# A change to a kernel

A Trainium2 kernel in raw Bass. Each change is traced through the code before it is run; then its result is given, and at the end why.

## The inputs

From the reference program:

~~~python
D_MODEL = 1024
BATCH = 1
SEQ = 256
DEPTH = 1
HEAD_DIM = 64
A_HEADS = 8
DIL_PATTERNS = ((128, 1), (512, 4), (2048, 16))
DIL_BLOCK = 128
B_HEADS = 8
B_KV_HEADS = 2
B_GROUP = B_HEADS // B_KV_HEADS
CMP_LEN = 32
CMP_STRIDE = 16
CMP_HIDDEN = 128
SEL_BLOCK = 64
SEL_TOPN = 16
SEL_Q_CHUNK = 64
CMP_OVERLAP = (1.0, 2.0, 2.0, 2.0, 1.0)
WIN_LEN = 512
WIN_BLOCK = 128
N_BRANCH = 3
REL_BUCKETS = 32
REL_MAX_DIST = 2048
N_HEADS_TOTAL = A_HEADS + B_HEADS
FFN_HIDDEN = ((-(-8 * D_MODEL // 3)) + 255) // 256 * 256
RMS_EPS = 1e-6
A_WIDTH = A_HEADS * HEAD_DIM
B_WIDTH = B_HEADS * HEAD_DIM
KV_WIDTH = B_KV_HEADS * HEAD_DIM
GATE_WIDTH = B_HEADS * N_BRANCH
IN_SPLITS = (A_WIDTH, A_WIDTH, A_WIDTH, B_WIDTH, KV_WIDTH, KV_WIDTH, KV_WIDTH, KV_WIDTH, KV_WIDTH, KV_WIDTH, GATE_WIDTH)
IN_WIDTH = sum(IN_SPLITS)
SCALE = HEAD_DIM ** -0.5
DEPTH_2 = 2
GRID_W = 64
CTX_LEN = 256
ATT_HEADS = 8
ATT_HEAD_DIM = 64
ATT_QK_DIM = ATT_HEADS * 2 * ATT_HEAD_DIM
Q_BLOCK = 128
def setup_inputs(seed=0):
    out = dict(first_inputs(seed))
    for name, value in second_inputs(seed + 1).items():
        if name != "x":
            out[name + "_2"] = value
    return out
def setup_inputs(seed=0):
    import zlib
    import numpy as np
    out = dict(_drawn_inputs(seed))
    spreads = {}
    factors = {'norm1_g': 6.628,
     'rel_bias': 3.438,
     'cmp_k_b1': 8.0,
     'cmp_v_b1': 8.0,
     'norm2_g': 3.781,
     'norm_f_g': 2.703,
     'norm_mix_g_2': 3.022,
     'conv_b_2': 8.0,
     'ssd_d_2': 8.0,
     'ssd_norm_g_2': 5.019,
     'lambda_q1_2': 3.237,
     'lambda_k1_2': 8.0,
     'lambda_q2_2': 6.235,
     'lambda_k2_2': 7.09,
     'attn_subln_g_2': 6.591}
    for name, (base, spread) in spreads.items():
        noise = np.random.default_rng([zlib.crc32(name.encode()), seed]).standard_normal(out[name].shape)
        drawn = base * np.exp(spread * noise) if base else spread * noise
        out[name] = jnp.asarray(drawn.astype(out[name].dtype))
    for name, factor in factors.items():
        out[name] = (out[name] * factor).astype(out[name].dtype)
    return out
~~~

## The kernel

This version passes the check below. Parts that the changes do not touch are left out, as marked.

~~~python
import math
from contextlib import ExitStack
import numpy as np
import concourse.bass as bass
from concourse import mybir
S = 256
T = 512
D = 1024
P = 128
KC = D // P
HD = 64
NEG = -1.0e30
# ... lines 13 to 19 left out
SSD_Z = 3 * QKV
SSD_X = SSD_Z + DI
SSD_B = SSD_X + DI
SSD_C = SSD_B + 1024
SSD_DT = SSD_C + 1024
GATE_A = SSD_DT + 64
GATE_S = GATE_A + D
SLOTS = 12
SKIPPED = "skipped"
LINE = 383
C_ID, C_UP, C_LO, C_ONE, C_PERM = 0, 128, 256, 384, 512
C_COS, C_SIN, C_CMP, C_SEL, C_STK = 640, 896, 1152, 1182, 1186
C_END = 1218
PARAM_ROWS = {
    "norm1_g": (0, 0), "norm2_g": (0, 8), "norm_f_g": (0, 16), "mix0": (0, 24), "mix1": (0, 32),
    "mlp0": (0, 40), "mlp1": (0, 48), "final": (0, 56), "ssdg0": (0, 64), "ssdg1": (0, 80),
    "c": (0, 96), "cctx": (0, 104), "subln0": (0, 112), "subln1": (0, 113), "kb1": (0, 114), "vb1": (0, 115),
    "ada0": (1, 0), "ada1": (1, 48),
    "cwA0": (2, 0), "cwB0": (3, 0), "cb0": (3, 64), "cwA1": (4, 0), "cwB1": (5, 0), "cb1": (5, 64),
}
PARAM_SIZE = [116, 96, 96, 96, 96, 96]
GEMMS = {"wout1": 8, "ffn1": 2 * FC1, "down1": 8}
for _l in range(2):
    GEMMS |= {f"wout2{_l}": 8, f"f1{_l}": 32, f"f2{_l}": 8}
BARRIERS = {"wout1": 3}
SEGMENTS = {"wout1": 1, "down1": 2, "wout20": 2, "f20": 2, "wout21": 1, "f21": 0}
ALONE = {"wout20": 2, "f20": 2, "f21": 2}
NORMS = {"wout1": 0, "down1": 1, "wout20": 2, "f20": 3, "wout21": 4, "f21": 5}
MID = {("ffn1", 8): (0, 2), ("down1", 2): (0, 4), ("wout20", 0): (0, 8), ("f10", 2): (1, 0), ("f10", 5): (1, 2),
       ("f10", 6): (1, 4), ("wout21", 0): (1, 8)}
def parts_of(pair):
    return [(pair[0], pair[1] + k, j) for k in range(2) for j in range(4)]
BESIDE = {}
for _ph, _steps, _parts in (("ffn1", range(1, 17, 2), parts_of((0, 2))), ("ffn1", (17, 19, 21), parts_of((0, 4))[:3]),
                            ("down1", range(5), parts_of((0, 4))[3:]), ("merge0", range(8), parts_of((0, 8))),
                            ("f10", range(24), parts_of((1, 0)) + parts_of((1, 2)) + parts_of((1, 4))),
                            ("merge1", range(8), parts_of((1, 8)))):
    for _s, _part in zip(_steps, _parts):
        BESIDE[_ph, _s] = _part
SUMMED = sorted(MID.values())
def conditions(pair):
    return 1 if pair[0] == 1 and pair[1] >= 4 else 2
GAP = {"wout1": (0, 0), "down1": (0, 6), "wout20": (0, 10), "f20": (1, 6), "wout21": (1, 10)}
QUICK = [(x, p, b) for p in range(4) for x in ("ga", "gs", "so", "ao") if p or x in ("so", "ao")
         for b in range(1 + (x == "so"))]
QUICK += [("wout20", n, 0) for n in range(1, 4)]
F10 = len(QUICK)
QUICK += [("f10", n, 0) for n in range(1, 16)] + [("f20", n, b) for n in range(4) for b in range(4)]
F20 = F10 + 15
END20 = len(QUICK) - 1
QUICK += [("f11", n, 0) for n in range(1, 16)] + [("f21", n, b) for n in range(4) for b in range(4)]
F11, F21, END21 = END20 + 1, END20 + 16, len(QUICK) - 1
LAST_BLOCK = {"so": 1, "f20": 3, "f21": 3}
def quick_keys(j):
    ph, n, b = QUICK[j]
    if ph in ("f20", "f21"):
        pair = [(ph, n, 4 * k + b) for k in range(2)]
    elif ph in ("f10", "f11", "wout20"):
        pair = [(ph, n // 2, 2 * (n % 2) + k) for k in range(2)]
    else:
        pair = [("merge", 0, 2 * n + k, ph + str(b) * (ph == "so")) for k in range(2)]
    return pair + [(ph + "sums", n, b, k) for k in range(2)]
def quick_first(j):
    return QUICK[j][2] == 0
def quick_last(j):
    return QUICK[j][2] == LAST_BLOCK.get(QUICK[j][0], 0)
def quick_group(j):
    return sum(quick_first(i) for i in range(j + 1)) - 1
GROUPS = quick_group(len(QUICK) - 1) + 1
def quick_banks(g):
    ph, n, _ = next(QUICK[j] for j in range(len(QUICK)) if quick_group(j) == g)
    if ph == "f21":
        return [4, 5, 5, 7]
    if ph in ("wout20", "f11"):
        start = 4 * (n - 1) + (2 if ph == "f11" else 0)
    else:
        start = 4 * (g - (quick_group(END20) if ph in ("f10", "f20") else 0)) + 2
    return [2 + (start + k) % 6 for k in range(4)]
def quick_half(j):
    return P if j >= F11 else S
# ... lines 100 to 106 stand in the diff
    bank = quick_banks(g)[k]
    for earlier in range(g - 1, -1, -1):
        if bank in quick_banks(earlier):
            return 3 * earlier + max(n for b, n in zip(quick_banks(earlier), (1, 1, 2, 3)) if b == bank)
    return 0
def tokens_of(j):
    ph, n, b = QUICK[j]
    of = {"ga": "xn", "gs": "xn", "f10": "xn2", "f11": "xn3"}.get(ph, ph)
    return of, 0 if ph in ("wout20", "f10", "f11", "f20", "f21") else n, b
TOKEN_SUMS = []
for _j in range(len(QUICK)):
    if tokens_of(_j) not in [_job[:3] for _job in TOKEN_SUMS]:
        TOKEN_SUMS.append((*tokens_of(_j), _j))
def sums_job(j):
    return [job[:3] for job in TOKEN_SUMS].index(tokens_of(j))
def sums_again(k):
    of, n, b, _ = TOKEN_SUMS[k]
    return any(job[0] == of and job[2] == b for job in TOKEN_SUMS[:k])
def sums_before(k):
    return sum(3 if sums_again(i) else 4 for i in range(k))
FWD = [2, 3, 0, 1]
BWD = [3, 2, 1, 0]
FRONT = ("x0", "x1", "B", "C", "z0", "z1")
def early_z(l, g):
    return l == 0 and g > 0
def front_order(l, g):
    return (0, 1, 4, 2, 3, 5) if early_z(l, g) else range(6)
YORDER = ([2, 3, 0, 1], [0, 1])
JOBS = ["A0", "B0", "A1", "B1", "A2", "B2", "B3", "A3"]
STEPS = [("A0",), ("C",)]
for _j in JOBS[1:]:
    STEPS += [(_j,)] if _j[0] == "A" else [(_j, 1), (_j, 0)]
FIRST = ("A0q", "A0k", "A0v", "pos")
FILL = {0: (("c0", "c1"), ("B01", "par0", "B23", "mlp", "Bk", "hid", "Bv", "cmp")),
        1: (("A1q",), ()), 2: ((), ("A1k",)), 3: (("A1v",), ("h0",)), 4: (("A2q",), ()), 5: (("A2k",), ()), 6: (("A2v",), ("h1",)),
        7: (("h2", "h3"), ("par1",)), 8: (("A3q",), ("h4",)), 9: (("A3k",), ("h5",)), 10: (("A3v",), ("h6",)),
        11: (("h7", "par2"), ("par3", "par4", "par5"))}
EARLY = {12: (8, 4), 13: (4, 6), 14: (4, 0)}
PIECES = list(FIRST) + [x for k in sorted(FILL) for part in FILL[k] for x in part]
LAST_OF = {"A0k": "A0q", "A1k": "A1q", "A2k": "A2q", "A3k": "A3q"}
WIDE = {"A0v": ((0, 1024, P), (P, 2816, 24)), "C": ((0, 2048, S),), "BQ0": ((0, 1536, S),), "BQ1": ((0, 1792, S),),
        "BS": ((0, 2304, S),), "BV": ((0, 2560, S),)}
MIXER = ["A0q", "A0k"] + list(WIDE) + [f"A{_i}{_t}" for _i in (1, 2, 3) for _t in "qkv"]
def state_parts(l):
    parts = []
    for i, ch in enumerate(YORDER[l]):
        for d, order in enumerate((FWD, BWD)):
            if order.index(ch):
                parts.append((i, d, order.index(ch)))
    return parts
def t5_buckets(dist):
    large = 16 + (np.log(np.maximum(dist, 1).astype(np.float32) / np.float32(16))
                  / math.log(2048 / 16) * 16).astype(np.int32)
    return np.where(dist < 16, dist, np.minimum(large, 31))
def constants():
    c = np.zeros((P, C_END), np.float32)
    p = np.arange(P)
    c[:, C_ID:C_ID + P] = np.eye(P)
    c[:, C_UP:C_UP + P] = p[:, None] <= p[None]
    c[:, C_LO:C_LO + P] = p[:, None] >= p[None]
    c[:, C_ONE:C_ONE + P] = 1.0
    inv = np.float32(10000.0) ** (-np.arange(16, dtype=np.float32) / 16)
    t = np.arange(S)
    ang = np.concatenate([(t // 64).astype(np.float32)[:, None] * inv, (t % 64).astype(np.float32)[:, None] * inv], 1)
    c[:, C_COS:C_COS + S] = np.cos(ang).T[p % 32]
    c[:, C_SIN:C_SIN + S] = np.sin(ang).T[p % 32] * np.where(p % 64 < 32, 1.0, -1.0)[:, None]
    for qt in range(2):
        ends = np.arange(15) * 16 + 31
        c[:, C_CMP + 15 * qt:C_CMP + 15 * qt + 15] = np.where(ends[None] <= (p + 128 * qt)[:, None], 0.0, NEG)
    for m in range(4):
        c[m::32, C_SEL + m] = 1.0
    c[:, C_STK:C_STK + 32] = p[:, None] % 32 == np.arange(32)[None]
    dist = np.arange(LINE) - 127
    hot = (t5_buckets(np.maximum(dist, 0))[None] == np.arange(32)[:, None]).astype(np.float32)
    times = (dist <= 128).astype(int) + (dist % 4 == 0) + (dist % 16 == 0)
    dilated = np.where((dist >= 0) & (times > 0), np.log(np.maximum(times, 1)), NEG)
    causal = np.where(dist >= 0, 0.0, NEG)
    lines = np.concatenate([np.tile(dilated, (8, 1)), np.tile(causal, (8, 1))]).astype(np.float32)
    return {"const": c, "onehot": hot, "lines": lines}
def span(at, n):
# ... lines 187 to 189 left out
def weight_tiles(a):
# ... lines 191 to 237 left out
    for l in range(2):
# ... lines 239 to 250 left out
        if l == 0:
# ... lines 252 to 255 left out
            for j, (x, n, b) in enumerate(QUICK[:F10]):
# ... lines 257 to 282 left out
        for i in range(8):
            for t in range(4):
                col((f"f1{l}", i, t), m1, (4 * i + t) * P)
                beside(f"f1{l}", 4 * i + t)
                if t % 2 and i + t > 1:
                    tiles += [(key, []) for key in quick_keys((F10, F11)[l] + 2 * i + t // 2 - 1)[2:]]
# ... lines 289 to 297 left out
def build(nc, a, out):
# ... lines 299 to 311 left out
    with ctx:
# ... lines 313 to 425 left out
        q_s, q_v, q_t, q_p1, q_p2, q_p7, q_rel = (
            sem(f"quick_{x}") for x in ("weights_summed", "weights_summed_by_vector", "tokens_summed", "first_kept", "second", "seventh", "read"))
# ... lines 428 to 482 left out
        def kept_at(j):
            ph, n, _ = QUICK[j]
# ... lines 485 to 536 left out
        def _(pool):
# ... lines 538 to 554 left out
            row("final", vec(a["final_norm_g_2"]))
# ... lines 556 to 588 left out
            for l in range(2):
# ... lines 590 to 639 left out
                for j in (range(F11) if l == 0 else range(F11, END21 + 1)):
                    if by_vector(j):
# ... lines 642 to 660 left out
        def _(act):
# ... lines 662 to 828 left out
            for l in range(2):
# ... lines 830 to 1005 left out
                def first_kept(j):
                    act.wait_ge(q_p2, j + 1)
                    if QUICK[j][0] in ("ga", "gs", "so", "ao") and QUICK[j][1]:
                        act.wait_ge(m_free, 2 * QUICK[j][1])
                    if QUICK[j][0] == "wout20":
# ... lines 1011 to 1020 left out
                if l == 0:
                    for j in range(F10 - 3):
                        if quick_last(j):
                            first_kept(j)
                        if QUICK[j][0] in ("ga", "gs"):
# ... lines 1026 to 1038 left out
                for n in range(1, 16):
                    j = (F10, F11)[l] + n - 1
# ... lines 1041 to 1059 left out
        def _(pe):
# ... lines 1061 to 1409 left out
            def quick(j):
                ph, n, b = QUICK[j]
# ... lines 1412 to 1417 left out
                H, l = quick_half(j), int(j >= F11)
# ... lines 1419 to 1436 left out
                if j in (F10 + 1, F11 + 1):
# ... lines 1438 to 1444 left out
                if j in (F10, F11):
                    pe.wait_ge(g_free, 4 + g_before[f1] + 2)
                pe.wait_ge(q_v if by_vector(j) else q_s, weights_made(j))
# ... lines 1448 to 1471 left out
            for l in range(2):
# ... lines 1473 to 1816 left out
                for j in range((F10, F11)[l], (END20, END21)[l] + 1):
                    quick(j)
                    ph, n, b = QUICK[j]
# ... lines 1820 to 1829 left out
        def _(dve):
# ... lines 1831 to 2066 left out
            def residual(ph, times, n, n_tok, gate, l=0):
# ... lines 2068 to 2070 left out
                for i in range(times):
                    for t in range(n):
# ... lines 2073 to 2089 left out
                        if ph == "f21":
                            dve.drain()
                            V.tensor_scalar(xnT[:, c, S:T], hT[:, c, 0:S], prm("final", k=c), None, ALU.mult)\
# ... lines 2093 to 2112 left out
            for l in range(2):
# ... lines 2114 to 2249 left out
                    dve.drain()
                    carried(g, 2)
                    if l == 0:
                        masked(g, 2)
                        masked(g, 3)
                    elif not more:
                        masked(g, 1)
                    if more:
                        conv(g + 1, 2)
                        conv(g + 1, 3)
                    if not more:
                        rope(0)
                    R("skip", 2 * g + 2)
                    R("gated", 2 * g + 2)
                    for t in range(2):
                        R("ychunk", n_ch * (g + 1))
                        y = yz[:, 2 * g + t, 0:nt]
                        V.tensor_tensor(y, y, PS[2 + t][:, 0:nt], ALU.add)
                    dve.drain()
                    for t in range(2):
                        y = yz[:, 2 * g + t, 0:nt]
                        V.tensor_tensor(y, y, zs[:, g % 2, t, 0:nt], ALU.mult).then_inc(ssd["y1"], 1)
                dve.wait_ge(cs_out, 16 * (l + 1))
                name = f"att{l}"
                nq = nt // P
                us = units[name]
                def tokens_summed(k):
                    b11, b12, b21, b22, t1, t2, t4 = quarters(k)
                    if sums_again(k):
                        V.tensor_tensor(t2, b12, b11, ALU.add).then_inc(q_t, 1)
                        dve.drain()
                        V.tensor_tensor(t1, b22, t2, ALU.subtract).then_inc(q_t, 1)
                        yield
                        V.tensor_tensor(t4, b21, t2, ALU.subtract).then_inc(q_t, 1)
                        return
                    V.tensor_tensor(t1, b12, b11, ALU.subtract).then_inc(q_t, 1)
                    dve.drain()
                    yield
                    V.tensor_tensor(t2, b22, t1, ALU.subtract).then_inc(q_t, 1)
                    dve.drain()
                    yield
                    V.tensor_tensor(t4, b21, t2, ALU.subtract).then_inc(q_t, 1)
                    yield
                    V.tensor_tensor(b12, b22, b12, ALU.subtract).then_inc(q_t, 1)
                def all_summed(k):
                    for _ in tokens_summed(k):
                        pass
                def used(j):
                    made(dve, quick_keys(j)[3])
                def gained(c, m, part, gate, H):
                    h = hT[:, c, m * H:m * H + H]
                    return V.scalar_tensor_tensor(out=h, in0=part, scalar=modc[:, l, gate + c, 0 if l else m:1 if l else m + 1],
                                                  in1=h, op0=ALU.mult, op1=ALU.add)
                def combined(j, gate=None):
                    g, n, H, at = quick_group(j), QUICK[j][1], quick_half(j), third_at(j)
                    bank_a, bank_d, bank_c, bank_b = quick_banks(g)
                    whole = kept_at(j)
                    c11, both, c22 = whole[:, 0:H], whole[:, H:3 * H], whole[:, 3 * H:4 * H]
                    u4u3 = both.rearrange("p (a n) -> p a n", a=2)
                    dve.wait_ge(q_p1, g + 1)
                    made(dve, quick_keys(j)[0])
                    if bank_d == bank_c:
                        dve.wait_ge(q_p7, j + 1)
                    V.tensor_tensor(c22, c11, PS[bank_d][:, 0:H], ALU.add)
                    V.tensor_tensor(c11, c11, PS[bank_a][:, H:2 * H], ALU.add).then_inc(q_rel, 1)
                    dve.wait_ge(q_p7, j + 1)
                    dve.drain()
                    V.tensor_tensor(u4u3, c22.unsqueeze(1).to_broadcast([P, 2, H]),
                                    PS[bank_c][:, at:at + 2 * H].rearrange("p (a n) -> p a n", a=2), ALU.add)
                    dve.drain()
                    V.tensor_tensor(c22, both[:, H:2 * H], PS[bank_c][:, at:at + H], ALU.add).then_inc(q_rel, 1)
                    if gate is not None:
                        gained(2 * n, 0, c11, gate, H)
                        dve.drain()
                        gained(2 * n + 1, 1, c22, gate, H)
                    used(j)
                    dve.drain()
                    V.tensor_tensor(both, both, PS[bank_b][:, 0:2 * H], ALU.add).then_inc(q_rel, 1)
                    if gate is not None:
                        dve.drain()
                        gained(2 * n, 1, both[:, 0:H], gate, H).then_inc(g_free, 1)
                        gained(2 * n + 1, 0, both[:, H:2 * H], gate, H).then_inc(g_free, 1)
                def weights_summed(j):
                    if j > len(QUICK) - 1 or not by_vector(j):
                        return
                    wa, wb, w1, w2 = quick_weights(dve, j)
                    V.tensor_tensor(w1[:, 0:4, :], wb[:, 0:4, :], wb[:, 4:8, :], ALU.add)
                    dve.drain()
                    V.tensor_tensor(wb[:, 0:4, :], wa[:, 0:4, :], wb[:, 0:4, :], ALU.subtract)
                    V.tensor_tensor(w1[:, 4:8, :], w1[:, 0:4, :], wa[:, 0:4, :], ALU.subtract)
                    dve.drain()
                    V.tensor_tensor(w2[:, 0:4, :], wa[:, 4:8, :], w1[:, 4:8, :], ALU.subtract).then_inc(q_v, 1)
                first_token_sums = tokens_summed(0)
                def out_of(s):
                    h, qt = us[s][0:2]
                    dve.wait_ge(u_pv["att"], 32 * l + s + 1)
                    V.tensor_scalar(otm[:, qt, h, :], PS[7][:, qt * P:(qt + 1) * P], cola[:, s % 4, 4:5], None, ALU.mult)\
                        .then_inc(u_out["att"], 1)
                for s, (h, qt, k0, nk) in enumerate(us):
                    c = cola[:, s % 4, :]
                    dve.wait_ge(u_sc["att"], 32 * l + s + 1)
                    V.tensor_reduce(c[:, 0:2], PSA[:, 2 * (s % 2):2 * (s % 2) + 2, 0:nk], AX.X, ALU.max, negate=True)\
                        .then_inc(u_mx["att"], 1)
                    if h < 7 and qt == nq - 1 and l == 0:
                        rope(h + 1)
                    dve.wait_ge(u_ex["att"], 64 * l + 2 * s + 2)
                    V.reciprocal(c[:, 4:6], c[:, 2:4])
                    dve.drain()
                    V.scalar_tensor_tensor(out=c[:, 6:7], in0=c[:, 2:3], scalar=c[:, 5:6], in1=small[:, 20 + l:21 + l],
                                           op0=ALU.mult, op1=ALU.mult)
                    dve.drain()
                    V.scalar_tensor_tensor(out=Pa[:, s % 2, 0, 0:nk], in0=Pa[:, s % 2, 1, 0:nk], scalar=c[:, 6:7],
                                           in1=Pa[:, s % 2, 0, 0:nk], op0=ALU.mult, op1=ALU.add).then_inc(u_pn["att"], 1)
                    if s == 0:
                        dve.wait_ge(ssd_sum, l + 1)
                        V.tensor_scalar(ssq[:, 0:nt], PS[6][:, 0:nt], 1.0 / DI, EPS, ALU.mult, ALU.add).then_inc(ssd_ms, 1)
                    if h < 7 and qt == nq - 1 and l == 1:
                        rope(h + 1)
                    if s:
                        out_of(s - 1)
                    if l == 0 and 20 <= s < 24:
                        next(first_token_sums, None)
                out_of(len(us) - 1)
                dve.wait_ge(o_sq, 32 * l + len(us))
                V.tensor_scalar(oss[:, 0:nq, :], oss[:, 0:nq, :], 1.0 / P, EPS, ALU.mult, ALU.add).then_inc(o_ms, 1)
                dve.wait_ge(o_rt, l + 1)
                V.reciprocal(oss[:, 0:nq, :], oss[:, 0:nq, :])
                dve.drain()
                for qt in range(nq):
                    V.tensor_tensor(otm[:, qt, :, :], otm[:, qt, :, :], oss[:, qt, :].unsqueeze(2).to_broadcast([P, 8, P]),
                                    ALU.mult).then_inc(o_nm, 1)
                for qt in range(nq):
                    for half in range(2):
                        dve.wait_ge(o_tr, 8 * l + 2 * qt + half + 1)
                        V.tensor_scalar(attT[:, 4 * half:4 * half + 4, qt * P:(qt + 1) * P],
                                        PS[2 * (qt % 2) + half][:, :].rearrange("p (h q) -> p h q", h=4),
                                        small[:, 24 + l:25 + l], None, ALU.mult).then_inc(o_kept, 1)
                dve.wait_ge(ssd_rt, l + 1)
                V.reciprocal(ssq[:, 0:nt], ssq[:, 0:nt])
                dve.drain()
                if l == 0:
                    for k in (1, 2):
                        all_summed(k)
                    sums("merge0", 0)
                    for j in range(F10 - 3):
                        ph, p, b = QUICK[j]
                        pair = mT[:, 2 * p:2 * p + 2, :]
                        halves = lambda v: v.rearrange("p (a n) -> p a n", a=2)
                        if ph == "so" and b == 0 and p:
                            sums("merge0", 2 * p)
                        if ph == "ao":
                            sums("merge0", 2 * p + 1)
                        k = sums_job(j) + 1
                        if 3 <= k < len(TOKEN_SUMS) and TOKEN_SUMS[k][0] in ("so", "ao", "xn") and TOKEN_SUMS[k][3] == j + 1:
                            used(TOKEN_SUMS[k - 1][3] - 1)
                            all_summed(k)
                        if quick_last(j):
                            combined(j)
                        if ph == "so" and b == 1:
                            dve.wait_ge(m_sig, 4 * p + 4)
                            V.tensor_tensor(halves(kept7[1]), halves(kept7[1]), ssq[:, :].unsqueeze(1).to_broadcast([P, 2, T]),
                                            ALU.mult)
                            dve.drain()
                            V.tensor_tensor(pair, pair, halves(kept7[1]), ALU.mult)
                        if ph == "ao":
                            dve.drain()
                            V.tensor_tensor(kept_at(j), kept_at(j), kept7[0], ALU.mult)
                            dve.drain()
                            V.tensor_tensor(pair, pair, halves(kept_at(j)), ALU.add).then_inc(m_free, 2)
                    k = sums_job(F10 - 1)
                    dve.drain()
                    last_sums_of_wout = tokens_summed(k)
                    for _ in range(3):
                        next(last_sums_of_wout)
                    dve.wait_ge(h_ready, 1)
                    for t in range(2):
                        made(dve, ("wout20", 0, t))
                        if t:
                            for _ in last_sums_of_wout:
                                pass
                        for m, lo, hi in segments(T):
                            last = gained(t, m, PS[6 + t][:, lo:hi], 16, S)
                        last.then_inc(g_free, 1)
                    for j in range(F10 - 3, F10):
                        n = QUICK[j][1]
                        summed("wout20", 2 * n - 2, T)
                        summed("wout20", 2 * n - 1, T)
                        if n == 2:
                            adds(*MID["wout20", 0])
                        combined(j, 16)
                    normed("wout20", T, lambda c, m: acol[:, 1, c, m:m + 1])
                else:
                    for i in range(8):
                        dve.wait_ge(m_sig, 16 * l + 2 * i + 2)
                        V.tensor_tensor(mg[:, i % 2, 1, 0:nt], mg[:, i % 2, 1, 0:nt], ssq[:, 0:nt], ALU.mult)
                        made(dve, ("merge", l, i, "so1"))
                        V.tensor_tensor(mg[:, i % 2, 0, 0:nt], mg[:, i % 2, 0, 0:nt], PS[2 * (i % 2)][:, 0:nt], ALU.mult)
                        dve.drain()
                        V.tensor_tensor(mg[:, i % 2, 1, 0:nt], mg[:, i % 2, 1, 0:nt], PS[2 * (i % 2) + 1][:, 0:nt], ALU.mult)\
                            .then_inc(m_done, 1)
                        dve.drain()
                        V.tensor_tensor(mT[:, i, 0:nt], mg[:, i % 2, 0, 0:nt], mg[:, i % 2, 1, 0:nt],
                                        ALU.add).then_inc(m_free, 1)
                        sums(f"merge{l}", i)
                    residual(f"wout2{l}", 2, 4, nt, 16, l)
                    normed(f"wout2{l}", nt, lambda c, m: acol[:, 1, c, m:m + 1])
                f1, f2, first1, first2, final = (("f10", "f20", F10, F20, END20), ("f11", "f21", F11, F21, END21))[l]
                dve.wait_ge(n_sh, 8 * NORMS[f"wout2{l}"])
                k = sums_job(first1)
                sums_of_tokens = tokens_summed(k)
                for _ in range(3):
                    next(sums_of_tokens)
                sums(f1, 0)
                made(dve, (f1, 0, 1))
                for _ in sums_of_tokens:
                    pass
                adds(*GAP[f"wout2{l}"])
                sums(f1, 1)
                weights_summed(first1)
                k = sums_job(first2)
                for j in range(first1, final + 1):
                    ph, n, b = QUICK[j]
                    weights_summed(j + 1)
                    if ph == f1:
                        sums(f1, 2 * n)
                        sums(f1, 2 * n + 1)
                        if n % 2 == 0:
                            between(f1, n // 2 - 1)
                    if ph == f1 and n in (13, 15):
                        dve.wait_ge(g_free, 4 + g_before[f1] + 4 * (n - 11))
                        all_summed(k + (n - 13) // 2)
                    if ph == f2 and n == 0 and b < 2:
                        used(first2 - 1)
                        dve.wait_ge(g_free, 4 + g_before[f1] + 8 * (b + 3))
                        all_summed(k + 2 + b)
                    if ph == f2 and n and b == 0:
                        summed(f2, 2 * n - 2, nt)
                        summed(f2, 2 * n - 1, nt)
                    if quick_last(j):
                        combined(j, 40 if ph == f2 else None)
                        if ph == "f21":
                            dve.drain()
                            for c in (2 * n, 2 * n + 1):
                                V.tensor_scalar(xnT[:, c, S:T], hT[:, c, 0:S], prm("final", k=c), None, ALU.mult)\
                                    .then_inc(n_hg, 1)
                if l == 0:
                    normed(f2, T, lambda c, m: acol[:, 0, c, m:m + 1])
            dve.wait_ge(n_rt, roots("f21"))
            V.reciprocal(inverse[:, 0:2], root[:, 0:2]).then_inc(n_dg, 1)
            dve.wait_ge(out_t, KC)
            dve.drain()
            for t in range(2):
                V.tensor_scalar(ogt[:, t, 512:D], PS[2 * t + 1][:, :], inverse[:, t:t + 1], None, ALU.mult)\
                    .then_inc(out_v, 1)
NAMES = [
    "x", "norm1_g", "w_in", "rel_bias", "cmp_pos", "cmp_k_w1", "cmp_k_b1", "cmp_k_w2", "cmp_v_w1", "cmp_v_b1",
    "cmp_v_w2", "w_out", "norm2_g", "w_gate", "w_up", "w_down", "norm_f_g", "c_2", "ctx_2", "c_ctx_2", "ada_w_2",
    "ada_b_2", "norm_mix_g_2", "w_in_2", "conv_w_2", "conv_b_2", "dt_bias_f_2", "dt_bias_b_2", "a_log_f_2",
    "a_log_b_2", "ssd_d_2", "ssd_norm_g_2", "lambda_q1_2", "lambda_k1_2", "lambda_q2_2", "lambda_k2_2",
    "attn_subln_g_2", "w_attn_o_2", "w_ssd_o_2", "w_out_2", "norm_mlp_g_2", "w_mlp1_2", "w_mlp2_2", "final_norm_g_2",
]
def kernel(**inputs):
    import concourse.bacc as bacc
    from concourse.bass_utils import run_bass_kernel_spmd
    nc = bacc.Bacc("TRN2", target_bir_lowering=False, num_devices=1)
    arrays, aps = {}, {}
    for name, value in [(n, np.ascontiguousarray(inputs[n])) for n in NAMES] + list(constants().items()):
        arrays[f"in_{name}"] = value
        aps[name] = nc.dram_tensor(f"in_{name}", value.shape, mybir.dt.from_np(value.dtype), kind="ExternalInput").ap()
    out = nc.dram_tensor("out_0", (1, S, D), mybir.dt.float32, kind="ExternalOutput").ap()
    build(nc, aps, out)
    r = run_bass_kernel_spmd(nc, [arrays], core_ids=[0])
    return r.results[0]["out_0"]
~~~

## The check

Each version is built for the chip and then run in the instruction-level simulator with its race detector on. The run must end, and the outputs must be finite and agree with the reference within bounds. A version can fail by a data race, a semaphore race, a deadlock, NaN or inf, wrong values, a read of memory that it has not written, or a refusal by the build. The simulator fills memory that was never written with NaN and refuses most reads of bytes that still belong to an earlier tile.

## Change 1, to the kernel above

~~~diff
--- before.py
+++ after.py
@@ -100,7 +100,7 @@
 def third_at(j):
     return 2 * P if QUICK[j][0] == "f21" else 0
 def by_vector(j):
-    return False
+    return j >= F11
 def weights_made(j):
     return sum(by_vector(i) == by_vector(j) for i in range(j + 1))
 def quick_released(g, k):
~~~

### Trace

1. The diff has one hunk. `by_vector(j)` changes from always `False` to `j >= F11`. This touches no shape, bank or index directly. It decides which engine forms the weight sums of a quick job (Pool or VectorE), which semaphore TensorE waits on (`q_s` or `q_v`), and the counts from `weights_made`. The buffers concerned are the four tiles `wa, wb, w1, w2` of each quick job.

2. Numbers. In `QUICK`, p = 0 gives so, so, ao (3 jobs), and p = 1 to 3 give five each (15), plus three for `wout20`. So `F10` = 21. Fifteen `f10` jobs give `F20` = 36, and sixteen `f20` jobs give `END20` = 51. Then `F11` = 52, `F21` = 67, `END21` = 82 and `len(QUICK)` = 83. The vector jobs are 52 to 82, which are 31 jobs, all of layer 1.

3. TensorE side: `pe.wait_ge(q_v if by_vector(j) else q_s, weights_made(j))`. For j = 51 the wait is `q_s` at 52. For j = 52 it is `q_v` at 1, for j = 67 it is 16, and for j = 82 it is 31. Each `weights_summed` call ends in one `.then_inc(q_v, 1)`. The counts match provided VectorE makes exactly one call with effect per job.

4. Pool side: `for j in (range(F11) if l == 0 else range(F11, END21 + 1)):` followed by `if by_vector(j):`. The body of that branch is left out. In layer 0 it is never taken; in layer 1 it is taken for all 31 jobs. Whether it skips cleanly cannot be read from the printed lines.

5. Are the new VectorE operations ordered among themselves? `w1[:, 0:4, :]` is written from both halves of `wb`, then `dve.drain()`. After it, `wb[:, 0:4, :]` and `w1[:, 4:8, :]` are written from drained data; the two touch disjoint outputs, and the second does not read `wb`. Another drain comes before `w2[:, 0:4, :]` reads `w1[:, 4:8, :]`. The increment sits on the last operation, after that drain. These are plain tensor-tensor operations, so the body itself closes.

6. Which calls happen? The layer loop makes `weights_summed(first1)`, then `for j in range(first1, final + 1)` makes `weights_summed(j + 1)` before anything else in the trip.
   Layer 1: `first1` = 52 gives a call for 52. The trips j = 52 to 81 give 53 to 82. The trip j = 82 calls 83, stopped by `j > len(QUICK) - 1`. That makes 31 calls.
   Layer 0: `first1` = 21 returns at once. Trip j = 21 calls 22, and trip j = 36 calls 37; both return since they lie below 52.

7. What about the last trip of layer 0? There `final` = `END20` = 51, so the call is `weights_summed(52)`. The guard is `j > len(QUICK) - 1 or not by_vector(j)`: 52 > 82 is false, and `by_vector(52)` is now true. The body therefore runs in layer 0, for a layer 1 job. Before the change `by_vector` returned here. Step 3's proviso is broken: job 52 is summed twice, giving 32 increments against 31 waits.

8. Can that early call complete? It begins with `quick_weights(dve, j)`, whose body is left out, but it takes the engine as an argument, and among its results `wa` and `wb` are streamed weight tiles. The weights of job 52 are those of `f11`. Tile order follows `for l in range(2):` in `weight_tiles`, so `f11` tiles come after the layer 1 mixer's and `wout21`'s tiles. `SLOTS` is 12. Loading them needs TensorE to have consumed layer 1 tiles well beyond what twelve slots hold ahead.

9. What does TensorE need for that? Layer 1's projections take the normalised result of layer 0. VectorE produces it after this point: in trip 51, `weights_summed(j + 1)` precedes `combined(j, 40 ...)`, whose `gained` calls finish `hT` and increment `g_free`, and `normed(f2, T, ...)` follows the loop. With VectorE stopped inside the early call, job 51 is never combined and `normed("f20")` never runs. TensorE cannot consume the layer 1 tiles, so `f11` weights are never loaded. The cycle is closed on every schedule.

10. If the unseen helper did not wait for the load, the early call would instead read and overwrite slots holding other tiles, and the extra `q_v` would release TensorE one job early. No reading of the call is harmless.

11. The remaining place, layer 1's run-ahead of one job: `weights_summed(j + 1)` stands before `combined(j)`. Its slot waits are left out. It is not needed for the finding.

12. Ranking: the wait of VectorE in layer 0 for weights of layer 1 is met first and does not depend on timing. The doubled increment and doubled in-place update of `wb` lie behind it and would not be reached. The forecast is a hang at the end of layer 0's `f20` jobs.

Verdict before the run: it deadlocks (chance of passing: 4 in 100).

### Result

The version deadlocked.

~~~text
DeadlockException: Deadlock detected!
simulate(): machine quiescent with 52 timeline(s) still parked — deadlock:
  core 0 I-11338: parked on SemWait { wait: SyncWait { sync_type: semaphore, id: 162, ant_name: Some("norm_squares"), wait_mode: sem_ge_imm, wait_value: Some(31), wait_reg: None }, receive_overhead_ns: 29 }
  core 0 I-17599: parked on SemWait { wait: SyncWait { sync_type: semaphore, id: 109, ant_name: Some("slot_full9"), wait_mode: sem_ge_imm, wait_value: Some(560), wait_reg: None }, receive_overhead_ns: 11 }
  core 0 I-2256: parked on SemWait { wait: SyncWait { sync_type: semaphore, id: 208, ant_name: Some("dt_dve"), wait_mode: sem_ge_imm, wait_value: Some(16), wait_reg: None }, receive_overhead_ns: 8 }
[cut]
~~~

## Trying a fix

Step 7 found the fault and step 9 the cycle: trip 51 of layer 0 calls weights_summed(52). The wait for "slot_full9" at 560 is likely this call's, while "norm_squares" at 31 and "dt_dve" at 16 are likely waits behind it. Only the look-ahead across the layer's end has to go.

~~~diff
--- before.py
+++ after.py
@@ -2470,5 +2470,6 @@
                 for j in range(first1, final + 1):
                     ph, n, b = QUICK[j]
-                    weights_summed(j + 1)
+                    if j < final:
+                        weights_summed(j + 1)
                     if ph == f1:
                         sums(f1, 2 * n)
~~~

Layer 0 now makes no call with effect. Layer 1 makes one for 52 before the loop and thirty for 53 to 82 in it, so q_v reaches 31, as TensorE expects. The remaining risk is in layer 1: the sums of job j + 1 stand before combined(j), and the slot waits and the Pool branch are left out. The jobs before j are already combined by then, so the tiles should keep flowing. Chance of passing: 80 in 100.

The patched version passed the check.

The patched version passed, so the pass confirms the cause; it was not run on a chip. The patch cures the fault and gives up no part of the change, only a call that could not complete. One phrase of the forecast is false: "The jobs before j are already combined by then". `combined` runs only under `quick_last(j)`, so in `f21` blocks 0 to 2 of a group are still uncombined when block 3 comes. The lines that make the three waits shown are left out, so their owners are inferred, and so is the slot wait inside `quick_weights`. The pass itself shows only that the early call caused the hang.

## Why change 1 failed

The deciding rule is the code's program order, with the strict FIFO VectorE queue that the Trainium skill describes in its TensorE page. Before the change `by_vector` was always false, so the same call returned at once in every trip. The cycle needs no checker rule, so a chip would hang too (not run).

The trace in hindsight. The forecast was right. Step 7 decided it, and steps 8 and 9 carried it to the cycle, though the body of `quick_weights` and the order of the weight tiles are left out. The deadlock makes the alternative in step 10, a helper that does not wait for the load, unlikely.

The recount agrees: `F10` 21, `F20` 36, `F11` 52, `F21` 67, 31 vector jobs, and 32 would-be increments. Step 4 left the Pool branch open, and step 11 left open the run-ahead within layer 1. The patched version keeps that run-ahead and passes, which closes both doubts for the simulator. The second summing of job 52 is absent there.

To carry over. When a predicate that was constantly false is switched on, evaluate every lookahead call such as `j + 1` at the last trip of each outer pass. Check that an index belonging to the next pass does not make an in-order engine wait for data that its own later instructions must enable.
